# A change to a kernel

A Trainium2 kernel in Tile. Each change is traced through the code before it is run; then its result is given, and at the end why.

## The inputs

From the reference program:

~~~python
D_MODEL = 1024
BATCH = 1
SEQ = 512
DEPTH = 1
ATTN_GROUPS = ((128, 1), (512, 4), (2048, 16))
N_ATTN_GROUPS = len(ATTN_GROUPS)
HEADS_PER_GROUP = 6
ATTN_HEADS = N_ATTN_GROUPS * HEADS_PER_GROUP
HEAD_DIM = 64
ATTN_WIDTH = ATTN_HEADS * HEAD_DIM
ATTN_OUT_WIDTH = HEADS_PER_GROUP * HEAD_DIM
REL_BUCKETS = 32
REL_MAX_DISTANCE = 2048
POOL_WINDOWS = (2, 4, 8, 16)
POOL_WIDTH = D_MODEL
POOL_GROUP = POOL_WIDTH // len(POOL_WINDOWS)
SSD_INNER = D_MODEL
SSD_HEAD_DIM = 64
SSD_HEADS = SSD_INNER // SSD_HEAD_DIM
SSD_GROUPS = 2
SSD_STATE = 128
SSD_CONV = 4
SSD_CHUNK = 128
SSD_XBC = SSD_INNER + 2 * SSD_GROUPS * SSD_STATE
D_FF = 2816
FFN_CONV = 3
N_BRANCH = 3
NORM_EPS = 1e-6
IN_SPLIT_SIZES = (ATTN_WIDTH, ATTN_WIDTH, ATTN_WIDTH, POOL_WIDTH, SSD_INNER, SSD_XBC, SSD_HEADS, N_BRANCH * D_MODEL)
IN_WIDTH = sum(IN_SPLIT_SIZES)
kernel_name = "hybrid_gated_dilattn_pool_ssd_trunk"
~~~

The reference program's inputs, by name, type and shape:

~~~text
x: float32 [1, 512, 1024]
rel_bias: float32 [32, 18]
ln1_g: float32 [1, 1024]
w_in: float32 [1, 1024, 10128]
b_gate: float32 [1, 3072]
w_a: float32 [1, 384, 1024]
pool_w: float32 [1, 4, 256, 256]
pool_scale: float32 [1, 1024]
w_b: float32 [1, 1024, 1024]
ssd_conv_w: float32 [1, 4, 1536]
ssd_conv_b: float32 [1, 1536]
ssd_dt_bias: float32 [1, 16]
ssd_a_log: float32 [1, 16]
ssd_d: float32 [1, 16]
ssd_norm_w: float32 [1, 1024]
w_c: float32 [1, 1024, 1024]
w_o: float32 [1, 1024, 1024]
ln2_g: float32 [1, 1024]
ffn_w_up: float32 [1, 1024, 5632]
ffn_conv_w: float32 [1, 3, 5632]
ffn_conv_b: float32 [1, 5632]
ffn_w_down: float32 [1, 2816, 1024]
final_g: float32 [1024]
~~~

## The kernel

This version passes the check below. Parts that the changes do not touch are left out, as marked.

~~~python
import math
from contextlib import ExitStack
import numpy as np
import concourse.bass as bass
import concourse.tile as tile
from concourse import mybir
from concourse._compat import with_exitstack
F32 = mybir.dt.float32
F32R = mybir.dt.float32r
AF = mybir.ActivationFunctionType
OP = mybir.AluOpType
AX = mybir.AxisListType
P = 128
S = 512
D = 1024
KD = D // P
EPS = 1e-6
HEADS = 6
DH = 64
AW = 1152
GROUPS = ((128, 1), (512, 4), (2048, 16))
BUCKETS = 32
MAXDIST = 2048
NEG = -1e30
SH = 16
DFF = 2816
KF = DFF // P
C_Q, C_K, C_V = 0, AW, 2 * AW
C_POOL = 3 * AW
C_Z = C_POOL + D
C_XBC = C_Z + D
C_DT = C_XBC + 1536
C_GATE = C_DT + SH
R_OFF = (0, 384, 640)
R_LEN = (384, 256, 256)
R_ALL = 896
STEPS = (1, 1, 4)
def _bucket(dist):
    half = BUCKETS // 2
    if dist < half:
        return dist
    large = half + int(math.log(dist / half) / math.log(MAXDIST / half) * (BUCKETS - half))
    return min(large, BUCKETS - 1)
def _constants():
    eye = np.eye(P, dtype=np.float32)
    flip = np.ascontiguousarray(eye[::-1])
    tri = np.triu(np.ones((P, P), np.float32))
    hot = np.zeros((BUCKETS + 1, R_ALL), np.float32)
    for (window, dil), off, n, zero, step in zip(GROUPS, R_OFF, R_LEN, (255, 127, 127), STEPS):
        for j in range(n):
            rel = (zero - j) // step
            if (zero - j) % step == 0 and 0 <= rel <= window // dil:
                hot[_bucket(rel * dil), off + j] = 1.0
            else:
                hot[BUCKETS, off + j] = NEG
    ramp = np.ones((4, 16), np.float32)
    for g in range(4):
        w = 2 << g
        for t in range(w):
            ramp[g, t] = w / (t + 1.0)
    return {"c_eye": eye, "c_flip": flip, "c_tri": tri, "c_hot": hot, "c_ramp": ramp}
class Job:
    def __init__(self, parts, k, c, body):
        self.parts, self.k, self.c, self.body = parts, k, c, body
        self.raw = self.split = None
@with_exitstack
def trunk(ctx: ExitStack, tc, out, x, rel_bias, ln1_g, w_in, b_gate, w_a, pool_w, pool_scale, w_b,
          ssd_conv_w, ssd_conv_b, ssd_dt_bias, ssd_a_log, ssd_d, ssd_norm_w, w_c, w_o, ln2_g,
          ffn_w_up, ffn_conv_w, ffn_conv_b, ffn_w_down, final_g, c_eye, c_flip, c_tri, c_hot, c_ramp):
    nc = tc.nc
    act, dve, pool, pe, sp = nc.scalar, nc.vector, nc.gpsimd, nc.tensor, nc.sync
    x, w_in, w_a, w_b, w_c, w_o = x[0], w_in[0], w_a[0], w_b[0], w_c[0], w_o[0]
    w_up, w_down = ffn_w_up[0], ffn_w_down[0]
    out = out[0]
    cpool = ctx.enter_context(tc.tile_pool(name="const", bufs=1))
    rows = ctx.enter_context(tc.tile_pool(name="rows", bufs=1))
    wraw = ctx.enter_context(tc.tile_pool(name="wraw", bufs=2))
    wspl = ctx.enter_context(tc.tile_pool(name="wspl", bufs=2))
    upool = ctx.enter_context(tc.tile_pool(name="upool", bufs=1))
    big = ctx.enter_context(tc.tile_pool(name="big", bufs=NBIG))
    alp = ctx.enter_context(tc.tile_pool(name="alp", bufs=3))
    tiny = ctx.enter_context(tc.tile_pool(name="tiny", bufs=8))
    psum = ctx.enter_context(tc.tile_pool(name="psum", bufs=4, space=bass.MemoryType.PSUM))
    dram = ctx.enter_context(tc.tile_pool(name="dram", bufs=1, space=bass.MemoryType.DRAM))
    if ORDERED:
        ctx.enter_context(tc.manual_schedule(engines=ORDERED))
    def T(name, dt=F32, shape=(P, S)):
        return big.tile(list(shape), dt, name=name, tag="t")
    def A(name):
        return alp.tile([P, S], F32, name=name, tag="al")
    def MM(name):
        return psum.tile([P, S], F32, name=name, tag="mm")
    def SM(name):
        return psum.tile([P, S], F32, name=name, tag="sm")
    def small(name, shape, dt=F32):
        return tiny.tile(list(shape), dt, name=name, tag="tiny")
    eye = cpool.tile([P, P], F32, name="eye")
    tri = cpool.tile([P, P], F32, name="tri")
    ones = cpool.tile([P, P], F32, name="ones")
    waiting, running = [], []
    def step():
        for it in list(running):
            try:
                next(it)
            except StopIteration:
                running.remove(it)
        if waiting:
            it = waiting.pop(0)
            running.append(it)
            try:
                next(it)
            except StopIteration:
                running.remove(it)
    def finish():
        while waiting or running:
            step()
    def fetch(job):
        raw = job.raw = wraw.tile([P, job.k, job.c], F32, name="raw", tag="raw")
        at = 0
        for src in job.parts:
            n = src.shape[-1]
            sp.dma_start(raw[:, :, at:at + n], src)
            at += n
    def split(job, cuts=1):
        k, c = job.k, job.c
        h = wspl.tile([P, k, c], F32R, name="wh", tag="wh")
        l = wspl.tile([P, k, c], F32R, name="wl", tag="wl")
        w = c // cuts
        for i in range(cuts):
            o = slice(i * w, (i + 1) * w)
            act.copy(h[:, :, o], job.raw[:, :, o])
            dve.tensor_sub(l[:, :, o], job.raw[:, :, o], h[:, :, o].bitcast(F32))
        job.split = h, l
    def wsrc(w, k0, k1, c0, c1):
        return w[k0 * P:k1 * P, c0:c1].rearrange("(k p) c -> p k c", p=P)
    def mm3(ps, wh, wl, xh, xl, ks, first=True, last=True, flip=False):
        n, total = 0, 3 * len(ks)
        for a, b in ((wh, xh), (wh, xl), (wl, xh)):
            for k in ks:
                l, r = (b(k), a(k)) if flip else (a(k), b(k))
                pe.matmul(ps, l, r, start=first and n == 0, stop=last and n == total - 1)
                n += 1
    def chunk_a(ps, ws, j, xh, xl, ks, lo=0, hi=S, k0=0):
        wh, wl = ws
        mm3(ps[:, lo:hi], lambda k: wh[:, k0 + k, j * P:(j + 1) * P],
            lambda k: wl[:, k0 + k, j * P:(j + 1) * P],
            lambda k: xh(k)[:, lo:hi], lambda k: xl(k)[:, lo:hi], ks)
    def jobs_a(w, c0, count, xh, xl, nk, evac, width=256):
        per = width // P
        for i in range(0, count, per):
            def body(ws, i=i):
                for j in range(per):
                    ps = MM("pa")
                    chunk_a(ps, ws, j, xh, xl, range(nk))
                    evac(i + j, ps)
                    step()
            yield Job([wsrc(w, 0, nk, c0 + i * P, c0 + i * P + width)], nk, width, body)
    def jobs_b(parts_of, c, xh, xl, nk, evac, kstep=4, mk=None, blocks=range(4), tail=0):
        acc = {}
        starts = list(range(0, nk, kstep))
        held = []
        def use(k0, k1, ws, tb):
            wh, wl = ws
            mm3(acc[tb][:, :c], lambda k: wh[:, k - k0, :], lambda k: wl[:, k - k0, :],
                lambda k: xh(k, tb), lambda k: xl(k, tb), range(k0, k1),
                k0 == 0, k1 == nk, flip=True)
        for n, k0 in enumerate(starts):
            k1 = min(nk, k0 + kstep)
            def body(ws, n=n, k0=k0, k1=k1):
                if n == 0:
                    for tb in blocks:
                        acc[tb] = (mk or MM)("pb")
                late = n >= len(starts) - tail
                if late:
                    held.append((k0, k1, ws))
                if late and n < len(starts) - 1:
                    return
                for tb in blocks:
                    for a in (held if late else [(k0, k1, ws)]):
                        use(*a, tb)
                    if k1 == nk:
                        evac(tb, acc[tb])
                    step()
            yield Job(parts_of(k0, k1), k1 - k0, c, body)
    def rstd_of(ss, cols, n):
        sq, v, r, t, r2 = (small(nme, [P, cols]) for nme in ("sq", "v", "r", "rt", "r2"))
        dve.tensor_scalar(v, ss, 1.0 / n, EPS, OP.mult, OP.add)
        act.activation(sq, v, AF.Sqrt)
        dve.reciprocal(r, sq)
        if cols == 1:
            dve.scalar_tensor_tensor(t, r, v, r, OP.mult, OP.mult)
        else:
            dve.tensor_mul(t, r, r)
            dve.tensor_mul(t, t, v)
        dve.tensor_scalar(t, t, -0.5, 1.5, OP.mult, OP.add)
        dve.tensor_mul(r2, t, r)
        return r2
    def squares(eng, src, ss):
        junk = T("junk")
        if eng is act:
            act.activation(junk, src, AF.Square, accum_out=ss)
        else:
            dve.scalar_tensor_tensor(junk, src, 1.0, src, OP.mult, OP.mult, accum_out=ss)
    def grow(src):
        g = rows.tile([P, D], F32, name="grow", tag="grow")
        sp.dma_start(g, src.partition_broadcast(P))
        return g
    def norm_to_T(halves, g, uh, ul, tb):
        ss = small("ss", [P, 2])
        squares(act, halves[0], ss[:, 0:1])
        squares(dve, halves[1], ss[:, 1:2])
        xg = T("xg")
        pool.tensor_tensor(xg, halves[1], g[:, S:], OP.mult)
        s1 = small("s1", [P, 1])
        dve.tensor_tensor(s1, ss[:, 0:1], ss[:, 1:2], OP.add)
        r = rstd_of(s1, 1, D)
        us = [T("u0"), T("u1")]
        dve.scalar_tensor_tensor(us[0], halves[0], r, g[:, :S], OP.mult, OP.mult)
        act.mul(us[1], xg, r)
        yield
        for h in range(2):
            ps = SM("uT")
            for j in range(4):
                pe.transpose(ps[:, j * P:(j + 1) * P], us[h][:, j * P:(j + 1) * P], eye)
            pv = ps.rearrange("p (j t) -> p j t", j=4)
            hh = uh[:, 4 * h:4 * h + 4, tb * P:(tb + 1) * P]
            act.copy(hh, pv)
            dve.tensor_sub(ul[:, 4 * h:4 * h + 4, tb * P:(tb + 1) * P], pv, hh.bitcast(F32))
    uh = upool.tile([P, KD, S], F32R, name="uh", tag="uh")
    ul = upool.tile([P, KD, S], F32R, name="ul", tag="ul")
    def uhk(k):
        return uh[:, k, :]
    def ulk(k):
        return ul[:, k, :]
    def columns(specs, name):
        total = sum(n for _, n in specs)
        r = T(name + "r")
        c = cpool.tile([P, total], F32, name=name)
        at, offs = 0, []
        for src, n in specs:
            sp.dma_start(r[at:at + n, :P], src)
            offs.append(at)
            at += n
        def turn():
            ps = SM(name + "p")
            pe.transpose(ps[:, :total], r[:total, :P], eye[:total, :total])
            dve.tensor_copy(c, ps[:, :total])
        return c, offs, turn
    bias = []
    def bias_rows():
# ... lines 251 to 254 left out
        rd = dram.tile([HEADS, R_ALL], F32, name="rdram")
        dve.memset(relb[:, :18], 1.0)
        sp.dma_start(relb[:BUCKETS, :18], rel_bias)
        sp.dma_start(hot[0][:BUCKETS + 1, :S], c_hot[:, :S])
        sp.dma_start(hot[1][:BUCKETS + 1, :R_ALL - S], c_hot[:, S:])
        sp.dma_start(fl[:, :P], c_flip)
        yield
        def part(tiles, lo, n):
            i = lo // S
            return tiles[i][:, lo - i * S:lo - i * S + n]
        ps_r = [SM("psr0"), SM("psr1")]
        for g, (off, n) in enumerate(zip(R_OFF, R_LEN)):
            lo = off
            while lo < off + n:
                m = min(off + n, (lo // S + 1) * S) - lo
                pe.matmul(part(ps_r, lo, m)[:HEADS], relb[:BUCKETS + 1, 6 * g:6 * g + 6],
                          part(hot, lo, m)[:BUCKETS + 1], start=True, stop=True)
                lo += m
        for i in range(2):
            m = (S, R_ALL - S)[i]
            dve.tensor_copy(rv[i][:HEADS, :m], ps_r[i][:HEADS, :m])
            sp.dma_start(rd[:, i * S:i * S + m], rv[i][:HEADS, :m])
        for i in range(6):
            b = T(f"b{i}")
            spans = ((0, 256, 0),) if i < 3 else ((1, P, 0), (2, P, 256))
            for g, width, at in spans:
                src = bass.AP(tensor=rd.tensor, offset=rd.offset + R_OFF[g] + 2 * (i % 3) * R_ALL,
                              ap=[[1, P], [R_ALL, 2], [1, width]])
# ... lines 283 to 291 left out
    def bias_of(g, h):
        if g == 0:
            return bias[h // 2][:, (h % 2) * 256:(h % 2) * 256 + 256]
        o = 256 * (g - 1) + (h % 2) * P
        return bias[3 + h // 2][:, o:o + P]
    def perm(ap, g):
        return ap if g == 0 else ap.rearrange("p (j r) -> p r j", r=4)
    def grouped(ap, g):
        return ap if g == 0 else ap.rearrange("p (r j) -> p r j", r=4)
    def vstat(u, k, g, b):
        return u[:, k, b * P:(b + 1) * P] if g == 0 else u[:, k, b:S:4]
    dtr = cpool.tile([P, 4, SH], F32, name="dtr")
    V, QK, OT, NM, LS = {}, {}, {}, {}, {}
    def v_jobs(g):
        extra = SH if g == 0 else 0
        def parts(k0, k1):
            c = C_V + 384 * g
            r = [wsrc(w_in, k0, k1, c, c + 384)]
            if extra:
                r.append(wsrc(w_in, k0, k1, C_DT, C_DT + SH))
            return r
        def evac(tb, ps):
            t = T(f"v{g}")
            (act.copy if tb % 2 else dve.tensor_copy)(t[:, :384], ps[:, :384])
            if extra:
                dve.tensor_copy(dtr[:, tb, :], ps[:, 384:400])
            V[g, tb] = t
        return jobs_b(parts, 384 + extra, lambda k, tb: vstat(uh, k, g, tb),
                      lambda k, tb: vstat(ul, k, g, tb), KD, evac)
    def qk_jobs(g):
        for i in range(3):
            def body(ws, i=i):
                for j, which in enumerate("qk"):
                    ps = MM("pqk")
                    chunk_a(ps, ws, j, uhk, ulk, range(KD))
                    t = T(f"{which}{g}")
                    if which == "q":
                        act.mul(grouped(t, g), perm(ps, g), 0.125)
                    else:
                        dve.tensor_copy(grouped(t, g), perm(ps, g))
                    QK[which, g, i] = t
                    step()
            cq, ck = C_Q + 384 * g + i * P, C_K + 384 * g + i * P
            yield Job([wsrc(w_in, 0, KD, cq, cq + P), wsrc(w_in, 0, KD, ck, ck + P)], KD, 256, body)
    def attend(g):
        nm = cpool.tile([P, 4, HEADS], F32, name=f"nm{g}")
        ls = cpool.tile([P, 4, HEADS], F32, name=f"ls{g}")
        if g == 0:
            banks = [[(1, 0, 2), (2, 1, 2)], [(3, 2, 2), (0, 0, 1)]]
        else:
            banks = [[(n, n, 1) for n in range(4)]]
        outs = {}
        def item(h, nb, bank):
            c, pb = h // 2, DH * (h % 2)
            q, k = QK["q", g, c], QK["k", g, c]
            b = bias_of(g, h)
            ps = SM("ps")
            off, spans = 0, []
            for n, kb, w in bank:
                pe.matmul(ps[:, off:off + w * P], q[pb:pb + DH, n * P:(n + 1) * P],
                          k[pb:pb + DH, kb * P:(kb + w) * P], start=True, stop=True)
                spans.append((n, kb, w, off))
                off += w * P
            total = off
            sb, pr = T("sb"), T("pr")
            if g == 0 and total == 384:
                dve.tensor_tensor(sb[:, :256], ps[:, :256], b, OP.add)
                dve.tensor_tensor(sb[:, 256:384], ps[:, 256:384], b[:, P:], OP.add)
                for n, kb, w, off in spans:
                    dve.tensor_reduce(nm[:, n, h:h + 1], sb[:, off:off + w * P],
                                      AX.X, OP.max, negate=True)
            else:
                n = len(bank)
                dve.tensor_tensor(sb.rearrange("p (n c) -> p n c", n=n),
                                  ps.rearrange("p (n c) -> p n c", n=n),
                                  b.unsqueeze(1).to_broadcast([P, n, S // n]), OP.add)
                n0 = bank[0][0]
                dve.tensor_reduce(nm[:, n0:n0 + n, h], sb.rearrange("p (n c) -> p n c", n=n),
                                  AX.X, OP.max, negate=True)
            for n, kb, w, off in spans:
                act.activation(pr[:, off:off + w * P], sb[:, off:off + w * P], AF.Exp,
                               bias=nm[:, n, h:h + 1], accum_out=ls[:, n, h:h + 1])
            yield
            yield
            pt = SM("pt")
            for o in range(0, total, P):
                pe.transpose(pt[:, o:o + P], pr[:, o:o + P], eye)
            prt = T("prt")
            (act.copy if h % 2 else dve.tensor_copy)(prt[:, :total], pt[:, :total])
            yield
            if c not in outs:
                outs[c] = SM("po")
            po = outs[c]
            for n, kb, w, off in spans:
                for i in range(w):
                    pe.matmul(po[pb:pb + DH, n * P:(n + 1) * P],
                              V[g, kb + i][:, h * DH:(h + 1) * DH],
                              prt[:, off + i * P:off + (i + 1) * P], start=i == 0, stop=i == w - 1)
            if h % 2 and nb == len(banks) - 1:
                o = T(f"o{g}")
                (act.copy if c % 2 else dve.tensor_copy)(perm(o, g), grouped(po, g))
                OT[g, c] = o
        def stats():
            for src, store, nme in ((nm, NM, "nmT"), (ls, LS, "lsT")):
                ps = SM("pst")
                for n in range(4):
                    pe.transpose(ps[:HEADS, n * P:(n + 1) * P], src[:, n, :], eye)
                t = T(nme)
                dve.tensor_copy(perm(t[:HEADS], g), grouped(ps[:HEADS], g))
                store[g] = t
            return
            yield
        for h in range(HEADS):
            for nb, bank in enumerate(banks):
                waiting.append(item(h, nb, bank))
        waiting.append(stats())
    AO = []
    def combine():
# ... lines 410 to 426 left out
        wd = dram.tile([3, HEADS, S], F32, name="wd")
# ... lines 428 to 446 left out
    def split_o(c):
        ah, al = T("ah", F32R), T("al", F32R)
        act.copy(ah, OT[0, c])
        dve.tensor_sub(al, OT[0, c], ah.bitcast(F32))
        AO.append((ah, al))
    ramp = cpool.tile([P, 4, 16], F32, name="ramp")
    DP, YB = {}, {}
    def pool_evac(m, ps):
        g = m // 2
        w = 2 << g
        u = T("pu")
        act.copy(u, ps)
        cur, sh = u, 1
        while sh < w:
            nxt = T("psw")
            pool.tensor_tensor(nxt[:, sh:], cur[:, sh:], cur[:, :S - sh], OP.add)
            pool.tensor_copy(nxt[:, :sh], cur[:, :sh])
            cur, sh = nxt, sh * 2
        pool.tensor_tensor(cur[:, :w], cur[:, :w], ramp[:, g, :w], OP.mult)
        def later():
            yield
            d = T("pd")
            dve.scalar_tensor_tensor(d, cur, 1.0 / w, u, OP.mult, OP.subtract)
            dh, dl = T("pdh", F32R), T("pdl", F32R)
            act.copy(dh, d)
            dve.tensor_sub(dl, d, dh.bitcast(F32))
            DP[m] = (dh, dl)
        running.append(later())
    def pool_out_job():
        def body(ws):
            for m in range(8):
                g, j = m // 2, m % 2
                ps = MM("ppw")
                chunk_a(ps, ws, j, lambda k: DP[2 * g + k][0], lambda k: DP[2 * g + k][1], range(2),
                        k0=2 * g)
                yh, yl = T("ybh", F32R), T("ybl", F32R)
                sc = col[:, o_ps + m:o_ps + m + 1]
                act.mul(yh, ps, sc)
                dve.scalar_tensor_tensor(yl, ps, sc, yh.bitcast(F32), OP.mult, OP.subtract)
                YB[m] = (yh, yl)
                if m % 4 == 3:
                    step()
        yield Job([pool_w[0].rearrange("g (k p) d -> p (g k) d", p=P)], 8, 256, body)
    XS, YT, Y = {}, {}, {}
    def xbc_evac(m, ps):
        t = T("xcv")
        act.activation(t, ps, AF.Identity, bias=col[:, o_cb + m:o_cb + m + 1],
                       scale=col[:, o_cw + 36 + m:o_cw + 36 + m + 1])
        for k in range(3):
            sh = 3 - k
            dve.scalar_tensor_tensor(t[:, sh:], ps[:, :S - sh],
                                     col[:, o_cw + 12 * k + m:o_cw + 12 * k + m + 1],
                                     t[:, sh:], OP.mult, OP.add)
        XS[m] = t
    n16 = 4 * SH
    cst = {}
    def ssd_prep():
        f = lambda nme: cst.setdefault(nme, cpool.tile([P, n16], F32, name=nme))
        b16 = cst["b16"] = cpool.tile([P, 3, SH], F32, name="b16")
        for i, src in enumerate((ssd_dt_bias, ssd_a_log, ssd_d)):
            sp.dma_start(b16[:, i, :], src[0].partition_broadcast(P))
        yield
        v4 = lambda t: t.rearrange("p (a b) -> p a b", a=4)
        bc = lambda i: b16[:, i, :].unsqueeze(1).to_broadcast([P, 4, SH])
        xx, t, u, s, zz, dtv, a = (f(nme) for nme in ("dtx", "dtt", "dtu", "dts", "dtz", "dtv", "dta"))
        dve.tensor_tensor(v4(xx), dtr, bc(0), OP.add)
        dve.scalar_tensor_tensor(t, xx, -1.0, xx, OP.mult, OP.max)
        act.activation(t, t, AF.Exp, scale=-1.0)
        act.activation(b16[:, 1, :], b16[:, 1, :], AF.Exp)
        yield
        dve.tensor_scalar(u, t, 2.0, None, OP.add)
        dve.reciprocal(u, u)
        dve.tensor_mul(s, t, u)
        dve.tensor_mul(zz, s, s)
        dve.tensor_scalar(u, zz, 2.0 / 17, 2.0 / 15, OP.mult, OP.add)
        for d in (13, 11, 9, 7, 5, 3, 1):
            dve.tensor_mul(u, u, zz)
            dve.tensor_scalar(u, u, 2.0 / d, None, OP.add)
        dve.tensor_mul(u, u, s)
        dve.scalar_tensor_tensor(dtv, xx, 0.0, u, OP.max, OP.add)
        dve.scalar_tensor_tensor(v4(a), v4(dtv), -1.0, bc(1), OP.mult, OP.mult)
        yield
        ps = SM("pcs")
        pe.matmul(ps[:, :n16], tri, a, start=True, stop=True)
        pe.matmul(ps[:, n16:2 * n16], ones, a, start=True, stop=True)
        acs, tot, dec, ea = (f(nme) for nme in ("acs", "tot", "dec", "ea"))
        dve.tensor_copy(acs, ps[:, :n16])
        dve.tensor_copy(tot, ps[:, n16:2 * n16])
        dve.tensor_tensor(dec, tot, acs, OP.subtract)
        act.activation(dec, dec, AF.Exp)
        act.activation(tot, tot, AF.Exp)
        act.activation(ea, acs, AF.Exp)
        yield
        pt = SM("pact")
        for c in range(4):
            pe.transpose(pt[:SH, c * P:(c + 1) * P], acs[:, c * SH:(c + 1) * SH], eye)
        at = T("acst")
        dve.tensor_copy(at[:SH], pt[:SH])
        ad = cst["ad"] = dram.tile([SH, S], F32, name="ad")
        sp.dma_start(ad, at[:SH])
    def hb(t, c, h0, n=8):
        return t[:, c * SH + h0:c * SH + h0 + n].unsqueeze(2).to_broadcast([P, n, DH])
    def h3(t):
        return t.rearrange("p (h d) -> p h d", h=8)
    btok, prev = {}, {}
    def btok_item(gi):
        ps = SM("pbt")
        for c in range(4):
            pe.transpose(ps[:, c * P:(c + 1) * P], XS[8 + gi][:, c * P:(c + 1) * P], eye)
        t = btok[gi] = T("btok")
        act.copy(t, ps)
        return
        yield
    def ssd_item(c, gi):
# ... lines 561 to 568 left out
        ps = SM("pxs")
        for j in range(4):
            pe.transpose(ps[:, j * P:(j + 1) * P], XS[4 * gi + j][:, cs], eye)
        xc, y = T("xc"), T("y")
        dve.tensor_tensor(h3(xc), h3(ps), hb(dtv, c, 8 * gi), OP.mult)
        dve.tensor_tensor(h3(y), h3(ps), b16[:, 2, 8 * gi:8 * gi + 8].unsqueeze(2)
                          .to_broadcast([P, 8, DH]), OP.mult)
        Y[c, gi] = y
        pcb = SM("pcb")
        pe.matmul(pcb[:, :P], XS[8 + gi][:, cs], XS[10 + gi][:, cs], start=True, stop=True)
        cbt = T("cbt", F32, (P, P))
        dve.tensor_tensor(cbt, pcb[:, :P], tri, OP.mult)
        if c < 3:
            xd = T("xd")
            pool.tensor_tensor(h3(xd), h3(xc), hb(dec, c, 8 * gi), OP.mult)
        yield
        for q in range(2):
            a3 = als[q].rearrange("p (h l) -> p h l", h=4)
            for j in range(4):
                i = c * SH + 8 * gi + 4 * q + j
                dve.tensor_scalar(a3[:, j, :], a3[:, j, :], acs[:, i:i + 1], 0.0, OP.subtract, OP.min)
            act.activation(als[q], als[q], AF.Exp)
            eng = pool if q else dve
            eng.tensor_tensor(a3, a3, cbt.unsqueeze(1).to_broadcast([P, 4, P]), OP.mult)
        if c and c < 3:
            nw = T("st")
            pool.tensor_tensor(h3(nw), h3(prev[gi]), hb(tot, c, 8 * gi), OP.mult)
        yield
        yield
        py = SM("py")
        for q in range(2):
            for j in range(4):
                o = (4 * q + j) * DH
                pe.matmul(py[:, o:o + DH], als[q][:, j * P:(j + 1) * P], xc[:, o:o + DH],
                          start=True, stop=True)
        if c:
            po = SM("pyo")
            pe.matmul(po, XS[10 + gi][:, cs], prev[gi], start=True, stop=True)
            t = T("yo")
            dve.tensor_tensor(h3(t), h3(po), hb(ea, c, 8 * gi), OP.mult)
        dve.tensor_tensor(y, y, py, OP.add)
        if c:
            pool.tensor_tensor(y, y, t, OP.add)
# ... lines 612 to 620 left out
    def ssd_start():
        for m in range(12):
            act.activation(XS[m], XS[m], AF.Silu)
        for gi in range(2):
            waiting.append(btok_item(gi))
        for c in range(4):
            for gi in range(2):
                waiting.append(ssd_item(c, gi))
                waiting.append(iter(()))
    ssg = cpool.tile([P, 8], F32, name="ssg")
    def z_jobs(gi):
        def evac(tb, ps):
            t = T("zs")
            act.activation(t, ps, AF.Silu)
            y = Y[tb, gi]
            dve.tensor_tensor(y, y, t, OP.mult)
            squares(act, y, ssg[:, 4 * gi + tb:4 * gi + tb + 1])
        return jobs_b(lambda k0, k1: [wsrc(w_in, k0, k1, C_Z + S * gi, C_Z + S * gi + S)], S,
                      lambda k, tb: uh[:, k, tb * P:(tb + 1) * P],
                      lambda k, tb: ul[:, k, tb * P:(tb + 1) * P], KD, evac)
# ... lines 641 to 643 left out
        for tb in range(4):
# ... lines 645 to 658 left out
    MG, MH, SG = {}, {}, {}
    def gate_jobs(b, lo=0, hi=8):
        def evac(m, ps):
            s = SG[b, lo + m] = T("sg")
            o = o_bg + 8 * b + lo + m
            act.activation(s, ps, AF.Sigmoid, bias=col[:, o:o + 1])
        return jobs_a(w_in, C_GATE + b * D + lo * P, hi - lo, uhk, ulk, KD, evac)
    def branch_jobs(b, w, parts, nk, last=False):
        def evac(m, ps):
            s = SG[b, m]
            dve.tensor_tensor(s, s, ps, OP.mult)
            if m not in MG:
                MG[m] = s
                return
            (dve if last else pool).tensor_tensor(MG[m], MG[m], s, OP.add)
            if last:
                h, l = T("mgh", F32R), T("mgl", F32R)
                act.copy(h, MG[m])
                dve.tensor_sub(l, MG[m], h.bitcast(F32))
                MH[m] = (h, l)
        return jobs_a(w, 0, 8, lambda k: parts[k][0], lambda k: parts[k][1], nk, evac,
                      width=256 if nk > 4 else 512)
    X1 = {}
    nxt = {}
    def load_x1():
        nxt["g2"] = grow(ln2_g[0])
        for tb in range(4):
            for h in range(2):
                t = X1[tb, h] = T("x1")
                sp.dma_start(t, x[tb * P:(tb + 1) * P, h * S:(h + 1) * S])
    def wo_jobs(pair, h):
        def evac(tb, ps):
            t = X1[tb, h]
            dve.tensor_tensor(t, t, ps, OP.add)
            if h:
                if "uh" not in nxt:
                    nxt["uh"] = upool.tile([P, KD, S], F32R, name="uh2", tag="uh")
                    nxt["ul"] = upool.tile([P, KD, S], F32R, name="ul2", tag="ul")
                running.append(norm_to_T([X1[tb, 0], X1[tb, 1]], nxt["g2"], nxt["uh"], nxt["ul"], tb))
        return jobs_b(lambda k0, k1: [wsrc(w_o, k0, k1, h * S, h * S + S)], S,
                      lambda k, tb: MH[k][0][:, tb * P:(tb + 1) * P],
                      lambda k, tb: MH[k][1][:, tb * P:(tb + 1) * P], KD, evac,
                      blocks=(2 * pair, 2 * pair + 1))
    ACTS = {}
    ff = {}
    def ff_cols():
        ff["c0"], (ff["w0"],), t0 = columns([
            (ffn_conv_w[0].rearrange("k (c p) -> (k c) p", p=P)[0:128], 128)], "fcol0")
        ff["c1"], (ff["w1"], ff["b"]), t1 = columns([
            (ffn_conv_w[0].rearrange("k (c p) -> (k c) p", p=P)[128:132], 4),
            (ffn_conv_b[0].rearrange("(c p) -> c p", p=P), 44)], "fcol1")
        def turn():
            yield
            yield
            t0()
            t1()
        running.append(turn())
    def fw(k, m):
        i = 44 * k + m
        return ff["c0"][:, i:i + 1] if i < 128 else ff["c1"][:, i - 128:i - 127]
    HC = {}
    def up_evac(m, ps):
        t = HC[m] = T("hc")
        act.activation(t, ps, AF.Identity, bias=ff["c1"][:, ff["b"] + m:ff["b"] + m + 1], scale=fw(2, m))
        for k in range(2):
            sh = 2 - k
            dve.scalar_tensor_tensor(t[:, sh:], ps[:, :S - sh], fw(k, m), t[:, sh:], OP.mult, OP.add)
        if m < KF:
            act.activation(t, t, AF.Silu)
            return
        a = HC[m - KF]
        pool.tensor_tensor(a, a, t, OP.mult)
        def later():
            yield
            h, l = T("fh", F32R), T("fl", F32R)
            act.copy(h, a)
            dve.tensor_sub(l, a, h.bitcast(F32))
            ACTS[m - KF] = (h, l)
        running.append(later())
    def up_jobs():
        held = []
        for p in range(KF // 2):
            for half in range(2):
                def body(ws, p=p, half=half):
                    uh2, ul2 = nxt["uh"], nxt["ul"]
                    xh, xl = (lambda k: uh2[:, k, :]), (lambda k: ul2[:, k, :])
                    if p == 0:
                        for j in range(2):
                            ps = MM("pu")
                            chunk_a(ps, ws, j, xh, xl, range(KD), 0, 256)
                            held.append((ws, j, ps, KF * half + j))
                            step()
                        if half == 0:
                            return
                        for ws_, j, ps, m in held:
                            chunk_a(ps, ws_, j, xh, xl, range(KD), 256, S)
                            up_evac(m, ps)
                            step()
                        return
                    for j in range(2):
                        ps = MM("pu")
                        chunk_a(ps, ws, j, xh, xl, range(KD))
                        up_evac(KF * half + 2 * p + j, ps)
                        step()
                c = half * DFF + p * 256
                yield Job([wsrc(w_up, 0, KD, c, c + 256)], KD, 256, body)
    fin = {}
    def down_jobs(h):
        def evac(tb, ps):
            gf = fin["g"]
            t = X1[tb, h]
            dve.tensor_tensor(t, t, ps, OP.add)
            if h == 0:
                ss = fin[tb] = cpool.tile([P, 2], F32, name=f"fss{tb}")
                squares(act, t, ss[:, 0:1])
                pool.tensor_tensor(t, t, gf[:, :S], OP.mult)
                return
            ss = fin[tb]
            squares(act, t, ss[:, 1:2])
            s1 = small("s1", [P, 1])
            dve.tensor_tensor(s1, ss[:, 0:1], ss[:, 1:2], OP.add)
            r = rstd_of(s1, 1, D)
            dve.scalar_tensor_tensor(t, t, r, gf[:, S:], OP.mult, OP.mult)
            act.mul(X1[tb, 0], X1[tb, 0], r)
            for i in (1, 0):
                sp.dma_start(out[tb * P:(tb + 1) * P, i * S:(i + 1) * S], X1[tb, i])
        return jobs_b(lambda k0, k1: [wsrc(w_down, k0, k1, h * S, h * S + S)], S,
                      lambda k, tb: ACTS[k][0][:, tb * P:(tb + 1) * P],
                      lambda k, tb: ACTS[k][1][:, tb * P:(tb + 1) * P], KF, evac,
                      mk=(MM, SM)[h], tail=2 if h else 0)
    class Call:
        def __init__(self, fn):
            self.fn = fn
    def program():
        yield from jobs_a(w_in, C_POOL, 8, uhk, ulk, KD, pool_evac)
        yield Call(lambda: waiting.append(bias_rows()))
        yield from gate_jobs(1)
        yield from pool_out_job()
        yield from branch_jobs(1, w_b, YB, 8)
        for g in range(3):
            yield from v_jobs(g)
            yield from qk_jobs(g)
            yield Call(lambda g=g: attend(g))
            if g == 0:
                yield Call(lambda: waiting.insert(0, ssd_prep()))
        yield Call(lambda: waiting.append(combine()))
        yield from jobs_a(w_in, C_XBC, 12, uhk, ulk, KD, xbc_evac)
        yield Call(ssd_start)
        yield from gate_jobs(0)
        yield from branch_jobs(0, w_a, AO, 3)
        yield Call(lambda: cst.setdefault("norm_w", grow(ssd_norm_w[0])))
        yield from gate_jobs(2, 0, 4)
        yield from z_jobs(0)
        yield from z_jobs(1)
        yield Call(lambda: waiting.extend([y_norm(0), y_norm(1)]))
        yield from gate_jobs(2, 4, 8)
        yield Call(finish)
        yield from branch_jobs(2, w_c, YT, 8, last=True)
        yield Call(load_x1)
        for pair in range(2):
            for h in range(2):
                yield from wo_jobs(pair, h)
            if pair == 0:
                yield Call(ff_cols)
        yield from up_jobs()
        yield Call(lambda: fin.setdefault("g", grow(final_g)))
        yield Call(finish)
        yield from down_jobs(0)
        yield from down_jobs(1)
    jobs = list(program())
    weights = [j for j in jobs if isinstance(j, Job)]
    xin, warm = {}, small("warm", [P, 1])
    dve.memset(warm, 1.0)
    act.activation(warm, warm, AF.Sqrt)
    for tb in range(4):
        for h in range(2):
            t = xin[tb, h] = T("xin")
            sp.dma_start(t, x[tb * P:(tb + 1) * P, h * S:(h + 1) * S])
        if tb == 0:
            g1 = grow(ln1_g[0])
            sp.dma_start(eye, c_eye)
        if tb in (1, 3):
            fetch(weights[tb // 2])
    sp.dma_start(tri, c_tri)
    sp.dma_start(ramp, c_ramp.partition_broadcast(P))
    col, (o_cw, o_cb, o_bg, o_ps), turn = columns([
        (ssd_conv_w[0].rearrange("k (c p) -> (k c) p", p=P), 48),
        (ssd_conv_b[0].rearrange("(c p) -> c p", p=P), 12),
        (b_gate[0].rearrange("(c p) -> c p", p=P), 24),
        (pool_scale[0].rearrange("(c p) -> c p", p=P), 8)], "col")
    dve.memset(ones, 1.0)
    blocks = [norm_to_T([xin[tb, 0], xin[tb, 1]], g1, uh, ul, tb) for tb in range(4)]
    def go(tb):
        next(blocks[tb], None)
    first = []
    def begin(n, lo, hi):
        for j in range(2):
            if lo == 0:
                first.append(MM("pa"))
            chunk_a(first[2 * n + j], weights[n].split, j, uhk, ulk, range(KD), lo, hi)
            if hi == S:
                pool_evac(2 * n + j, first[2 * n + j])
                step()
    go(0), go(0), go(1)
    split(weights[0], 2)
    go(1)
    go(2)
    begin(0, 0, 256)
    go(2), go(3)
    split(weights[1])
    go(3)
    begin(1, 0, 256)
    turn()
    fetch(weights[2])
    fetch(weights[3])
    begin(0, 256, S)
    split(weights[2])
    begin(1, 256, S)
    n = 0
    for job in jobs:
        if not isinstance(job, Job):
            job.fn()
            continue
        if n >= 2:
            if n + 1 < len(weights) and weights[n + 1].split is None:
                split(weights[n + 1])
            if n + 2 < len(weights) and weights[n + 2].raw is None:
                fetch(weights[n + 2])
            if n + 3 < len(weights) and weights[n + 3].raw is None:
                fetch(weights[n + 3])
            job.body(job.split)
        n += 1
    finish()
from concourse.engine_type import EngineType
ORDERED = {EngineType.PE, EngineType.Activation, EngineType.DVE, EngineType.Pool}
NBIG = 55
_INS = ['x', 'rel_bias', 'ln1_g', 'w_in', 'b_gate', 'w_a', 'pool_w', 'pool_scale', 'w_b',
        'ssd_conv_w', 'ssd_conv_b', 'ssd_dt_bias', 'ssd_a_log', 'ssd_d', 'ssd_norm_w', 'w_c',
        'w_o', 'ln2_g', 'ffn_w_up', 'ffn_conv_w', 'ffn_conv_b', 'ffn_w_down', 'final_g']
def kernel(**inputs):
    import concourse.bacc as _bacc
    from concourse.bass_utils import run_bass_kernel_spmd as _run
    nc = _bacc.Bacc("TRN2", target_bir_lowering=False, num_devices=1, dynamic_dma_scratch_size=1024)
    arrays, args = {}, {}
    def put(name, a):
        a = np.ascontiguousarray(a)
        arrays[f"in_{name}_dram"] = a
        args[name] = nc.dram_tensor(f"in_{name}_dram", a.shape, mybir.dt.from_np(a.dtype),
                                    kind="ExternalInput").ap()
# ... lines 908 to 911 left out
    o = nc.dram_tensor("out_0_dram", (1, S, D), F32, kind="ExternalOutput").ap()
# ... lines 913 to 917 left out
~~~

## The check

Each version is built for the chip and then run in the instruction-level simulator with its race detector on. The run must end, and the outputs must be finite and agree with the reference within bounds. A version can fail by a data race, a semaphore race, a deadlock, NaN or inf, wrong values, a read of memory that it has not written, or a refusal by the build. The simulator fills memory that was never written with NaN and refuses most reads of bytes that still belong to an earlier tile. Tile gives a tile its slot at its first write; tiles of one tag take their slots in the order in which the code first writes them, while other ready work may be reordered; a deadlock over slots is found when the kernel is built. The race detector takes semaphore waits and drains, with what follows from them, as order. Queue order serves between TensorE's matmuls and transposes, except in the row-tile case below; on another engine it does not order a compute instruction's write after an earlier compute instruction's read, whatever the distance. It also counts as data races, when nothing orders them, two engines on one PSUM bank and 32-partition quadrant, reads included; two matmuls from different row tiles of one tiling mode into one bank and quadrant; and two Pool instructions in which different Q7 cores both read or both write the same 16 partitions, the cores being counted from each operand's start partition. A wait on an engine's compute instruction covers its earlier compute instructions. Most reads of SBUF or PSUM bytes last written under another tensor's name are refused, padding included.

## Change 1, to the kernel above

~~~diff
--- before.py
+++ after.py
@@ -63,6 +63,7 @@
     def __init__(self, parts, k, c, body):
         self.parts, self.k, self.c, self.body = parts, k, c, body
         self.raw = self.split = None
+        self.late = False
 @with_exitstack
 def trunk(ctx: ExitStack, tc, out, x, rel_bias, ln1_g, w_in, b_gate, w_a, pool_w, pool_scale, w_b,
           ssd_conv_w, ssd_conv_b, ssd_dt_bias, ssd_a_log, ssd_d, ssd_norm_w, w_c, w_o, ln2_g,
@@ -114,13 +115,14 @@
     def finish():
         while waiting or running:
             step()
-    def fetch(job):
+    def fetch(job, cuts=1):
         raw = job.raw = wraw.tile([P, job.k, job.c], F32, name="raw", tag="raw")
         at = 0
         for src in job.parts:
-            n = src.shape[-1]
-            sp.dma_start(raw[:, :, at:at + n], src)
-            at += n
+            n = src.shape[-1] // cuts
+            for i in range(cuts):
+                sp.dma_start(raw[:, :, at:at + n], src[:, :, i * n:(i + 1) * n])
+                at += n
     def split(job, cuts=1):
         k, c = job.k, job.c
         h = wspl.tile([P, k, c], F32R, name="wh", tag="wh")
@@ -180,7 +182,8 @@
                         use(*a, tb)
                     if k1 == nk:
                         evac(tb, acc[tb])
-                    step()
+                    if tb % 2:
+                        step()
             yield Job(parts_of(k0, k1), k1 - k0, c, body)
     def rstd_of(ss, cols, n):
         sq, v, r, t, r2 = (small(nme, [P, cols]) for nme in ("sq", "v", "r", "rt", "r2"))
@@ -205,19 +208,18 @@
         g = rows.tile([P, D], F32, name="grow", tag="grow")
         sp.dma_start(g, src.partition_broadcast(P))
         return g
-    def norm_to_T(halves, g, uh, ul, tb):
-        ss = small("ss", [P, 2])
+    def norm_squares(halves, g):
+        ss, xg = small("ss", [P, 2]), T("xg")
         squares(act, halves[0], ss[:, 0:1])
         squares(dve, halves[1], ss[:, 1:2])
-        xg = T("xg")
         pool.tensor_tensor(xg, halves[1], g[:, S:], OP.mult)
-        s1 = small("s1", [P, 1])
-        dve.tensor_tensor(s1, ss[:, 0:1], ss[:, 1:2], OP.add)
-        r = rstd_of(s1, 1, D)
+        return ss, xg
+    def norm_apply(halves, g, xg, r):
         us = [T("u0"), T("u1")]
         dve.scalar_tensor_tensor(us[0], halves[0], r, g[:, :S], OP.mult, OP.mult)
         act.mul(us[1], xg, r)
-        yield
+        return us
+    def norm_turn(us, uh, ul, tb):
         for h in range(2):
             ps = SM("uT")
             for j in range(4):
@@ -226,6 +228,13 @@
             hh = uh[:, 4 * h:4 * h + 4, tb * P:(tb + 1) * P]
             act.copy(hh, pv)
             dve.tensor_sub(ul[:, 4 * h:4 * h + 4, tb * P:(tb + 1) * P], pv, hh.bitcast(F32))
+    def norm_item(halves, g, uh, ul, tb):
+        ss, xg = norm_squares(halves, g)
+        s1 = small("s1", [P, 1])
+        dve.tensor_tensor(s1, ss[:, 0:1], ss[:, 1:2], OP.add)
+        us = norm_apply(halves, g, xg, rstd_of(s1, 1, D))
+        yield
+        norm_turn(us, uh, ul, tb)
     uh = upool.tile([P, KD, S], F32R, name="uh", tag="uh")
     ul = upool.tile([P, KD, S], F32R, name="ul", tag="ul")
     def uhk(k):
@@ -258,6 +267,7 @@
         sp.dma_start(hot[0][:BUCKETS + 1, :S], c_hot[:, :S])
         sp.dma_start(hot[1][:BUCKETS + 1, :R_ALL - S], c_hot[:, S:])
         sp.dma_start(fl[:, :P], c_flip)
+        yield
         yield
         def part(tiles, lo, n):
             i = lo // S
@@ -353,7 +363,7 @@
                 spans.append((n, kb, w, off))
                 off += w * P
             total = off
-            sb, pr = T("sb"), T("pr")
+            sb = T("sb")
             if g == 0 and total == 384:
                 dve.tensor_tensor(sb[:, :256], ps[:, :256], b, OP.add)
                 dve.tensor_tensor(sb[:, 256:384], ps[:, 256:384], b[:, P:], OP.add)
@@ -369,15 +379,14 @@
                 dve.tensor_reduce(nm[:, n0:n0 + n, h], sb.rearrange("p (n c) -> p n c", n=n),
                                   AX.X, OP.max, negate=True)
             for n, kb, w, off in spans:
-                act.activation(pr[:, off:off + w * P], sb[:, off:off + w * P], AF.Exp,
+                act.activation(sb[:, off:off + w * P], sb[:, off:off + w * P], AF.Exp,
                                bias=nm[:, n, h:h + 1], accum_out=ls[:, n, h:h + 1])
             yield
             yield
             pt = SM("pt")
             for o in range(0, total, P):
-                pe.transpose(pt[:, o:o + P], pr[:, o:o + P], eye)
-            prt = T("prt")
-            (act.copy if h % 2 else dve.tensor_copy)(prt[:, :total], pt[:, :total])
+                pe.transpose(pt[:, o:o + P], sb[:, o:o + P], eye)
+            (act.copy if h % 2 else dve.tensor_copy)(sb[:, :total], pt[:, :total])
             yield
             if c not in outs:
                 outs[c] = SM("po")
@@ -386,7 +395,7 @@
                 for i in range(w):
                     pe.matmul(po[pb:pb + DH, n * P:(n + 1) * P],
                               V[g, kb + i][:, h * DH:(h + 1) * DH],
-                              prt[:, off + i * P:off + (i + 1) * P], start=i == 0, stop=i == w - 1)
+                              sb[:, off + i * P:off + (i + 1) * P], start=i == 0, stop=i == w - 1)
             if h % 2 and nb == len(banks) - 1:
                 o = T(f"o{g}")
                 (act.copy if c % 2 else dve.tensor_copy)(perm(o, g), grouped(po, g))
@@ -526,6 +535,7 @@
         dve.scalar_tensor_tensor(dtv, xx, 0.0, u, OP.max, OP.add)
         dve.scalar_tensor_tensor(v4(a), v4(dtv), -1.0, bc(1), OP.mult, OP.mult)
         yield
+        yield
         ps = SM("pcs")
         pe.matmul(ps[:, :n16], tri, a, start=True, stop=True)
         pe.matmul(ps[:, n16:2 * n16], ones, a, start=True, stop=True)
@@ -588,8 +598,7 @@
                 i = c * SH + 8 * gi + 4 * q + j
                 dve.tensor_scalar(a3[:, j, :], a3[:, j, :], acs[:, i:i + 1], 0.0, OP.subtract, OP.min)
             act.activation(als[q], als[q], AF.Exp)
-            eng = pool if q else dve
-            eng.tensor_tensor(a3, a3, cbt.unsqueeze(1).to_broadcast([P, 4, P]), OP.mult)
+            dve.tensor_tensor(a3, a3, cbt.unsqueeze(1).to_broadcast([P, 4, P]), OP.mult)
         if c and c < 3:
             nw = T("st")
             pool.tensor_tensor(h3(nw), h3(prev[gi]), hb(tot, c, 8 * gi), OP.mult)
@@ -680,6 +689,7 @@
                       width=256 if nk > 4 else 512)
     X1 = {}
     nxt = {}
+    late = []
     def load_x1():
         nxt["g2"] = grow(ln2_g[0])
         for tb in range(4):
@@ -694,7 +704,9 @@
                 if "uh" not in nxt:
                     nxt["uh"] = upool.tile([P, KD, S], F32R, name="uh2", tag="uh")
                     nxt["ul"] = upool.tile([P, KD, S], F32R, name="ul2", tag="ul")
-                running.append(norm_to_T([X1[tb, 0], X1[tb, 1]], nxt["g2"], nxt["uh"], nxt["ul"], tb))
+                it = norm_item([X1[tb, 0], X1[tb, 1]], nxt["g2"], nxt["uh"], nxt["ul"], tb)
+                next(it)
+                (late if pair else running).append(it)
         return jobs_b(lambda k0, k1: [wsrc(w_o, k0, k1, h * S, h * S + S)], S,
                       lambda k, tb: MH[k][0][:, tb * P:(tb + 1) * P],
                       lambda k, tb: MH[k][1][:, tb * P:(tb + 1) * P], KD, evac,
@@ -747,11 +759,14 @@
                             ps = MM("pu")
                             chunk_a(ps, ws, j, xh, xl, range(KD), 0, 256)
                             held.append((ws, j, ps, KF * half + j))
-                            step()
+                            if len(held) in (2, 3):
+                                next(late.pop(0), None)
                         if half == 0:
                             return
-                        for ws_, j, ps, m in held:
+                        for n, (ws_, j, ps, m) in enumerate(held):
                             chunk_a(ps, ws_, j, xh, xl, range(KD), 256, S)
+                            if n == 1:
+                                ff["late"].prepare()
                             up_evac(m, ps)
                             step()
                         return
@@ -761,7 +776,10 @@
                         up_evac(KF * half + 2 * p + j, ps)
                         step()
                 c = half * DFF + p * 256
-                yield Job([wsrc(w_up, 0, KD, c, c + 256)], KD, 256, body)
+                job = Job([wsrc(w_up, 0, KD, c, c + 256)], KD, 256, body)
+                if p == 0 and half:
+                    job.late, ff["late"] = True, job
+                yield job
     fin = {}
     def down_jobs(h):
         def evac(tb, ps):
@@ -828,46 +846,59 @@
     jobs = list(program())
     weights = [j for j in jobs if isinstance(j, Job)]
     xin, warm = {}, small("warm", [P, 1])
+    dve.memset(ones, 1.0)
     dve.memset(warm, 1.0)
     act.activation(warm, warm, AF.Sqrt)
-    for tb in range(4):
+    wm = SM("wm")
+    for i in range(WARM):
+        pe.matmul(wm[:, :P], ones, ones, start=True, stop=True)
+    def load_x(tb):
         for h in range(2):
             t = xin[tb, h] = T("xin")
             sp.dma_start(t, x[tb * P:(tb + 1) * P, h * S:(h + 1) * S])
-        if tb == 0:
-            g1 = grow(ln1_g[0])
-            sp.dma_start(eye, c_eye)
-        if tb in (1, 3):
-            fetch(weights[tb // 2])
-    sp.dma_start(tri, c_tri)
+    load_x(0)
+    load_x(1)
+    g1 = grow(ln1_g[0])
+    sp.dma_start(eye, c_eye)
+    fetch(weights[0], 2)
+    fetch(weights[1])
+    load_x(2)
+    load_x(3)
     sp.dma_start(ramp, c_ramp.partition_broadcast(P))
     col, (o_cw, o_cb, o_bg, o_ps), turn = columns([
         (ssd_conv_w[0].rearrange("k (c p) -> (k c) p", p=P), 48),
         (ssd_conv_b[0].rearrange("(c p) -> c p", p=P), 12),
         (b_gate[0].rearrange("(c p) -> c p", p=P), 24),
         (pool_scale[0].rearrange("(c p) -> c p", p=P), 8)], "col")
-    dve.memset(ones, 1.0)
-    blocks = [norm_to_T([xin[tb, 0], xin[tb, 1]], g1, uh, ul, tb) for tb in range(4)]
-    def go(tb):
-        next(blocks[tb], None)
-    first = []
+    sp.dma_start(tri, c_tri)
+    def norm_pair(tb):
+        pairs = [[xin[t, 0], xin[t, 1]] for t in (tb, tb + 1)]
+        sq = [norm_squares(p, g1) for p in pairs]
+        s2 = small("s2", [P, 2])
+        for i in range(2):
+            dve.tensor_tensor(s2[:, i:i + 1], sq[i][0][:, 0:1], sq[i][0][:, 1:2], OP.add)
+        r = rstd_of(s2, 2, D)
+        us = [norm_apply(pairs[i], g1, sq[i][1], r[:, i:i + 1]) for i in range(2)]
+        return lambda: [norm_turn(us[i], uh, ul, tb + i) for i in range(2)]
+    first = [MM("pa") for _ in range(4)]
     def begin(n, lo, hi):
-        for j in range(2):
-            if lo == 0:
-                first.append(MM("pa"))
-            chunk_a(first[2 * n + j], weights[n].split, j, uhk, ulk, range(KD), lo, hi)
-            if hi == S:
+        wh, wl = weights[n].split
+        for a, b, i in ((wh, uh, 0), (wh, ul, 1), (wl, uh, 2)):
+            for j in range(2):
+                for k in range(KD):
+                    pe.matmul(first[2 * n + j][:, lo:hi], a[:, k, j * P:(j + 1) * P], b[:, k, lo:hi],
+                              start=i + k == 0, stop=i == 2 and k == KD - 1)
+        if hi == S:
+            for j in range(2):
                 pool_evac(2 * n + j, first[2 * n + j])
                 step()
-    go(0), go(0), go(1)
+    norm_pair(0)()
     split(weights[0], 2)
-    go(1)
-    go(2)
     begin(0, 0, 256)
-    go(2), go(3)
-    split(weights[1])
-    go(3)
+    split(weights[1], 2)
+    go = norm_pair(2)
     begin(1, 0, 256)
+    go()
     turn()
     fetch(weights[2])
     fetch(weights[3])
@@ -880,18 +911,23 @@
             job.fn()
             continue
         if n >= 2:
-            if n + 1 < len(weights) and weights[n + 1].split is None:
-                split(weights[n + 1])
-            if n + 2 < len(weights) and weights[n + 2].raw is None:
-                fetch(weights[n + 2])
-            if n + 3 < len(weights) and weights[n + 3].raw is None:
-                fetch(weights[n + 3])
+            def prepare(n=n):
+                if n + 1 < len(weights) and weights[n + 1].split is None:
+                    split(weights[n + 1])
+                for m in (n + 2, n + 3):
+                    if m < len(weights) and weights[m].raw is None:
+                        fetch(weights[m])
+            if job.late:
+                job.prepare = prepare
+            else:
+                prepare()
             job.body(job.split)
         n += 1
     finish()
 from concourse.engine_type import EngineType
 ORDERED = {EngineType.PE, EngineType.Activation, EngineType.DVE, EngineType.Pool}
 NBIG = 55
+WARM = 24
 _INS = ['x', 'rel_bias', 'ln1_g', 'w_in', 'b_gate', 'w_a', 'pool_w', 'pool_scale', 'w_b',
         'ssd_conv_w', 'ssd_conv_b', 'ssd_dt_bias', 'ssd_a_log', 'ssd_d', 'ssd_norm_w', 'w_c',
         'w_o', 'ln2_g', 'ffn_w_up', 'ffn_conv_w', 'ffn_conv_b', 'ffn_w_down', 'final_g']
~~~

### Trace

1. The diff in order.
- `Job.late`, `fetch(job, cuts)`: two DMAs into halves of one `raw` tile.
- `jobs_b`: `step()` only when `tb` is odd.
- `norm_to_T` splits into `norm_squares`, `norm_apply`, `norm_turn`, `norm_item`.
- `bias_rows` and `ssd_prep` each gain one `yield`.
- `attend.item`: `sb` replaces `pr` and `prt` (tag `t`).
- `ssd_item`: both mask products are now on DVE.
- `wo_jobs`: the first phase runs in `evac`; pair 1 goes to `late`.
- `up_jobs`: `late` is drained and `prepare` deferred.
- Prologue: `wm` (tag `sm`), 24 matmuls on `ones`, reordered DMAs, `norm_pair`, interleaved `begin`.
- Main loop: `prepare`; module constant `WARM`.

2. `fetch(weights[0], 2)`: n = 256 // 2 = 128, so i = 0 fills columns 0:128 and i = 1 fills 128:256 from the same source columns. With cuts = 1, the V job's parts of 384 and 16 still land at 0 and 384. All sources are three-dimensional, `pool_w` included, so `src[:, :, ...]` is a legal index. The whole tile is written before `split` reads it.

3. Warm-up: is `ones` written first? `dve.memset(ones, 1.0)` now stands ahead of the matmuls. `wm` is an unread bank; its slot's next writer is a full-height PE instruction, and PE order serves there. `WARM` exists at module level when `trunk` is called. Nothing reads `wm`, so its value cannot reach an output.

4. `norm_pair`, tag `tiny` with 8 slots. In order of first write: warm, ss, ss, s2, v, sq, r, rt, r2, which is nine. Does the ninth find a slot? `warm`'s last access is `act.activation(warm, warm, AF.Sqrt)`, far earlier in ACT order, and both `ss` are finished by the two adds. The second pair finds only the first pair's `r2` possibly live, last read by `act.mul(us[1], xg, r)`, before the second pair's work. With cols = 2 the else branch computes t = r·r, then t·v, the same Newton step. Column i of `r` goes with `pairs[i]`, and `norm_turn(us[i], ..., tb + i)` writes columns (tb+i)·128. The tile `s2` is wholly written by two adds. This is consistent.

5. `begin`, accumulation. For n = 0, lo = 0: (wh,uh,0), then j = 0 with k = 0..7, j = 1 with k = 0..7, then i = 1, i = 2. `start=i + k == 0` parses as (i+k) == 0, true once per j; `stop` is true once, at i = 2, k = 7. Can interleaving lose partial sums? The PSUM page of the Trainium skill says a `first_mm` clears the written bits of the whole 2 KiB bank. But `first[2n+j]` are four separate `[P, S]` float32 tiles, one bank each. Columns 256:512 restart the bank only after columns 0:256 have completed; bits are cleared there, not data. The evacuation reads all 512 columns after that.

6. `begin` inputs: `norm_pair(0)()` fills uh/ul columns 0:256 before `begin(0, 0, 256)`. `go()` fills 256:512 before `begin(0, 256, S)`. `split(weights[1], 2)` comes before `begin(1, 0, 256)`. Splits 0 and 1 fill both `wspl` slots; `split(weights[2])` follows the last use of split 0. Four `mm` tiles fit four slots, and the next `MM` follows the evacuations.

7. `item` in place. For g = 0, total = 384: the adds fill `sb[:, :384]`, the reduces read it, then Exp overwrites each span after `nm` exists. Transposes read `sb`, `pt` is copied back over `sb[:, :total]`, and the matmuls read that. Could the copy overtake a transpose still reading? It needs `pt[:, :total]`, written by all those transposes, and Tile tracks the overlap. For g = 1, 2 the width is 512 throughout. Each read meets the intended version of the data.

8. Halved steps: does anything get consumed too early? Before v_jobs(0) `bias_rows` has 8 + 2 + 8 = 18 steps, ample for one more yield as far as the printed part shows. After attend(0), waiting holds 13 + `ssd_prep` = 14. v1 and qk1 give 4 + 6 = 10 steps: 4 left, +7 = 11. v2 and qk2 give 10: 1 left, +7 + combine = 9. The xbc jobs give 12 steps: combine starts at the ninth and the last g = 2 item, started at the seventh, ends at the tenth, ahead of combine in `running`. Formerly combine started at the eighth, so it has 12 phases before `branch_jobs(0)` instead of 13. Its yields are left out; one phase fewer is the only loss.

9. SSD: 18 entries wait after `ssd_start`; 8 + 8 + 4 = 20 steps precede z_jobs. The last items start at steps 15 (gi = 0) and 17 (gi = 1). The printed final `y` phase is three steps later, 18 and 20. z evacuation begins after two more steps. `ad` is written by `ssd_prep` during v1/qk1, well before. Lines 612 to 620 are left out, but several phases of slack remain.

10. Slots of tag `t`, since items finish later. At step 6 of v2/qk2: V0 4, V1 and QK1 10, V2 and QK2 6, OT0 3, statistics 2, MG 8, bias 3, `sb` about 4: about 40 of 55. Items hold one tile now rather than up to two at once. At the xbc middle, step 7: XS 7, V2 4, QK2 2, OT 7, statistics 4, MG 8, bias 1, sb 4: 37. The FFN peak (44 ACTS, 8 X1) is unchanged; the four late `us` tiles die before the first `up_evac`. No allocation seen waits on later code.

11. `wo_jobs`: pair 0, tb = 0 and 1 put their iterators into `running` after `next(it)`; the `step()` at tb = 1 turns both, so uh2 columns 0:256 exist before `up_jobs`. All readers of the old `uh` precede uh2's first write. Pair 1 puts two into `late`. `jobs_b.body` assigns its own local `late`, so the list is not shadowed in `evac` or in `up_jobs.body`. Held lengths run 1, 2 (pop tb 2), 3 (pop tb 3), 4: two pops for two entries, both before any chunk with columns 256:S.

12. `ff_cols` turn: needs three steps. Pair 1 gives 2 jobs × 2 halves × 1 = 4, so `t0()` and `t1()` run at the third, before `up_evac` reads `ff["c1"]`.

13. Deferred `prepare`: the split after half 1 needs the `wspl` slot of half 0. Had it come before the body, ACT would sit on that slot while tb 3's `act.copy` stood behind it. `ff["late"].prepare()` runs at n == 1, after `chunk_a` for held[1], half 0's last use, and after both turns. `prepare(n=n)` binds the right index, and `job.prepare` is set before `job.body`. The following job then finds `split` set. The cycle is closed off.

14. DVE mask product: `a3` and `cbt` are SBUF operands starting at partition 0, so no quadrant mismatch; Exp on ACT precedes through the tracked dependency. Two DVE products instead of one per engine change only time.

15. Weighing: the riskiest access is uh2 columns 256:512 with the slot reuse around it; `if len(held) in (2, 3): next(late.pop(0), None)` together with the `n == 1` placement closes it. The residue is the unseen yields of combine, with one phase fewer. No fault has appeared in the printed lines, so the forecast is a pass.

Verdict before the run: it passes the check (chance of passing: 86 in 100).

### Result

The version passed the check.

## Why change 1 passed

A near version deadlocked:

~~~text
DeadlockException: Deadlock detected!
Tile wh_5543 (needed by I-5545, InstTensorCopy from kernel.py::132) is waiting for a slot of tag 'wh' (without tag= or offset=, a tile's tag is its name) of pool 'wspl' (bufs=2); all of that tag's slots are held by wh_5393, wh_5473.
Tile raw_5547 (needed by I-5548, InstDMACopy from kernel.py::123) is waiting for a slot of tag 'raw' (without tag= or offset=, a tile's tag is its name) of pool 'wraw' (bufs=2); all of that tag's slots are held by raw_5397, raw_5477.
If the tiles on a line above must be live at the same time, raise bufs= for their tag or give some of them another tag.
  line 940, in kernel: with tile.TileContext(nc) as tc:
~~~

From that version to this one (the hunks that bear on the fault; 4 others are left out):

~~~diff
--- before.py
+++ after.py
@@ -64,4 +64,5 @@
         self.parts, self.k, self.c, self.body = parts, k, c, body
         self.raw = self.split = None
+        self.late = False
 @with_exitstack
 def trunk(ctx: ExitStack, tc, out, x, rel_bias, ln1_g, w_in, b_gate, w_a, pool_w, pool_scale, w_b,
@@ -764,6 +764,8 @@
                         if half == 0:
                             return
-                        for ws_, j, ps, m in held:
+                        for n, (ws_, j, ps, m) in enumerate(held):
                             chunk_a(ps, ws_, j, xh, xl, range(KD), 256, S)
+                            if n == 1:
+                                ff["late"].prepare()
                             up_evac(m, ps)
                             step()
@@ -775,5 +777,8 @@
                         step()
                 c = half * DFF + p * 256
-                yield Job([wsrc(w_up, 0, KD, c, c + 256)], KD, 256, body)
+                job = Job([wsrc(w_up, 0, KD, c, c + 256)], KD, 256, body)
+                if p == 0 and half:
+                    job.late, ff["late"] = True, job
+                yield job
     fin = {}
     def down_jobs(h):
@@ -907,10 +912,14 @@
             continue
         if n >= 2:
-            if n + 1 < len(weights) and weights[n + 1].split is None:
-                split(weights[n + 1])
-            if n + 2 < len(weights) and weights[n + 2].raw is None:
-                fetch(weights[n + 2])
-            if n + 3 < len(weights) and weights[n + 3].raw is None:
-                fetch(weights[n + 3])
+            def prepare(n=n):
+                if n + 1 < len(weights) and weights[n + 1].split is None:
+                    split(weights[n + 1])
+                for m in (n + 2, n + 3):
+                    if m < len(weights) and weights[m].raw is None:
+                        fetch(weights[m])
+            if job.late:
+                job.prepare = prepare
+            else:
+                prepare()
             job.body(job.split)
         n += 1
~~~

The change could most easily have broken around `split` for the job after up-projection half 1 (p == 0). Half 0's `wh`/`wl` are still needed by the column 256:S chunks in half 1's body. Those chunks need `uh2` columns for tb 3, which `norm_turn` writes with `act.copy` at `len(held)` 3, inside that same body.

The near version called `split` before the body. Its `act.copy` (I-5545, tile wh_5543) waited for a `wh` slot with both slots held, likely by half 0 and half 1. ACT keeps program order under `manual_schedule`, so tb 3's `act.copy` stood behind it, and the slot could never be released. raw_5547 is likely a consequence: one held `raw` tile is the one the stuck split has to read.

Here `job.late` defers the work, and `if n == 1: ff["late"].prepare()` follows the `chunk_a` that last uses half 0. Both late turns are already issued by then.

The kernel before the change also split before the body, safely: its `step()` calls issued tb 3's turn inside half 0's body. The deciding rule, two slots plus in-order ACT, comes from the code and the message.

On a chip. No chip run of this version is shown, and a pass in the simulator leaves that open.

The trace in hindsight. The forecast was right. Step 13 decided it: it found the cycle that the near version reports, with ACT sitting on the slot "while tb 3's `act.copy` stood behind it", and closed it by the `n == 1` placement. Step 11 supplied the two pops at lengths 2 and 3. Recounted: 14, 11 and 9 waiting entries, combine at the ninth step, and 18 and 20 for the last `y` phases all hold. Steps 8 and 9 rested on left-out lines (`bias_rows`, `combine`, the end of `ssd_item`), and step 10's tile counts were approximate. The pass settles those doubts for the simulator only.

To carry over. When work that fills an operand is moved into a later job's body, check whether a prefetch split issued before that body waits, on the same in-order engine, for a buffer slot that only that body can release.
